# A change to a kernel

A Trainium2 kernel in raw Bass. Each change is traced through the code before it is run; then its result is given, and at the end why.

## The inputs

From the reference program:

~~~python
D_MODEL = 1024
BATCH = 1
SEQ = 512
DEPTH = 2
MEM_LEN = 256
N_BRANCH = 4
CHUNK = 64
EPS = 1e-6
MLSTM_HEADS = 4
MLSTM_HD = D_MODEL // (N_BRANCH * MLSTM_HEADS)
MLSTM_W = MLSTM_HEADS * MLSTM_HD
CONV_WIDTH = 4
GLA_HEADS = 4
GLA_DK = D_MODEL // (2 * N_BRANCH * GLA_HEADS)
GLA_DV = D_MODEL // (N_BRANCH * GLA_HEADS)
GLA_QK_W = GLA_HEADS * GLA_DK
GLA_V_W = GLA_HEADS * GLA_DV
GLA_RANK = 16
GLA_TAU = 16.0
S5_GROUP = 16
S5_GROUPS = D_MODEL // (N_BRANCH * S5_GROUP)
S5_W = S5_GROUPS * S5_GROUP
S5_STATE = 64
S5_DT_MIN = 0.001
S5_DT_MAX = 0.1
HGRN_HEADS = 4
HGRN_DK = D_MODEL // (N_BRANCH * HGRN_HEADS)
HGRN_W = HGRN_HEADS * HGRN_DK
XATTN_HEADS = 4
XATTN_HD = D_MODEL // XATTN_HEADS
MLP_HIDDEN = 4 * D_MODEL
MIX_SPLIT_WIDTHS = (
    MLSTM_W, MLSTM_W, MLSTM_W, MLSTM_HEADS, MLSTM_HEADS, MLSTM_W,
    GLA_QK_W, GLA_QK_W, GLA_V_W, GLA_RANK, GLA_V_W,
    S5_W,
    HGRN_W, HGRN_W, HGRN_W, HGRN_W,
    N_BRANCH * D_MODEL,
)
~~~

The reference program's inputs, by name, type and shape:

~~~text
x: float32 [1, 512, 1024]
mem: float32 [1, 256, 1024]
norm_mix: float32 [2, 1024]
w_in: float32 [2, 1024, 7192]
mlstm_conv_w: float32 [2, 4, 512]
mlstm_conv_b: float32 [2, 512]
mlstm_i_bias: float32 [2, 4]
mlstm_f_bias: float32 [2, 4]
mlstm_norm: float32 [2, 256]
gla_w_a2: float32 [2, 16, 128]
gla_b_a: float32 [2, 128]
gla_norm: float32 [2, 256]
s5_lam_re: float32 [2, 16, 64]
s5_lam_im: float32 [2, 16, 64]
s5_b_re: float32 [2, 16, 64, 16]
s5_b_im: float32 [2, 16, 64, 16]
s5_c_re: float32 [2, 16, 16, 64]
s5_c_im: float32 [2, 16, 16, 64]
s5_d: float32 [2, 16, 16]
s5_log_step: float32 [2, 16]
s5_w_glu: float32 [2, 256, 512]
s5_b_glu: float32 [2, 512]
hgrn_lb_logits: float32 [2, 256]
hgrn_norm: float32 [2, 256]
w_branch: float32 [2, 4, 256, 1024]
w_out: float32 [2, 1024, 1024]
norm_xattn: float32 [2, 1024]
norm_mem: float32 [2, 1024]
xattn_w_q: float32 [2, 1024, 1024]
xattn_w_kv: float32 [2, 1024, 2048]
xattn_w_o: float32 [2, 1024, 1024]
norm_mlp: float32 [2, 1024]
mlp_w1: float32 [2, 1024, 4096]
mlp_w2: float32 [2, 4096, 1024]
norm_final: float32 [1024]
~~~

## The kernel

This version passes the check below. Parts that the changes do not touch are left out, as marked.

~~~python
from contextlib import ExitStack
import numpy as np
import concourse.bass as bass
from concourse import mybir
F32 = mybir.dt.float32
F32R = mybir.dt.float32r
I32 = mybir.dt.int32
ALU = mybir.AluOpType
ACT = mybir.ActivationFunctionType
P = 128
D = 1024
KC = D // P
# ... lines 13 to 15 left out
CH = 64
NCH = SEQ // CH
TT = SEQ // P
EPS = 1e-6
HD = 64
# ... lines 21 to 56 left out
def shape_constants():
# ... lines 58 to 74 left out
    both = np.zeros((P, 2, 256), np.float32)
# ... lines 76 to 83 left out
    pick = np.zeros((P, 36), np.float32)
# ... lines 85 to 92 left out
    tt = t[None, :]
# ... lines 94 to 117 left out
UNIT, UNITS = {}, []
for _name, _kind in BLOCKS:
    UNIT[_name] = len(UNITS)
    UNITS += [(_name, n) for n in range(4 if _kind == "full" else 1)]
NUNIT = len(UNITS)
# ... lines 123 to 128 stand in the diff
def is_last(u):
    name, part = UNITS[u]
    return part == units_of(name) - 1
# ... lines 132 to 135 left out
PER_LAYER = dict(
# ... lines 137 to 139 left out
    mlstm_mkt_done=2, mlstm_mkv_done=1, mlstm_mo_done=4, s5_ct_done=1, s5_bt_done=4, s5_kk_done=1, s5_w_done=1,
    s5_y_done=2, s5_glu_done=4, attn_sc_done=4, attn_pt_done=8, attn_o_done=8, rstd_ready=8, hi_ready=24,
# ... lines 142 to 148 stand in the diff
    gl_diff=13, gl_picked=10, gl_x=6, mlstm_cv_ready=4, mlstm_v1=3, gl_kdecay_ready=1, gl_state_ready=2,
    mlstm_ib_ready=4, mlstm_mex_v=2, mlstm_matt_ready=2, mlstm_mkt_ready=2, mlstm_ms_ready=2, mlstm_mh_ready=2,
# ... lines 151 to 154 left out
def build(nc, ins, out):
# ... lines 156 to 161 left out
    with ctx:
# ... lines 163 to 191 left out
        SM = sb("small", [P, 64])
        R = lambda a, n=1: YR[:, 8 + a:8 + a + n, :]
# ... lines 194 to 198 left out
        Rf = lambda a, n: flat(R(a, n))
# ... lines 200 to 203 left out
        ones64, neg_mask, reset = const("ones"), const("neg"), const("reset")
# ... lines 205 to 208 left out
        def of_layer(s, count):
            return s, count + now[0] * PER_LAYER[s.name]
# ... lines 211 to 213 left out
        def first_unit(name):
            return now[0] * NUNIT + UNIT[name]
        G = [[ctx.enter_context(nc.psum_tensor(f"gemm{s}{b}", [P, 512], F32)) for b in range(2)] for s in range(2)]
        MIX = ctx.enter_context(nc.psum_tensor("mix", [P, 4 * 512], F32))
        M = [MIX[:, 512 * b:512 * b + 512] for b in range(4)]
# ... lines 219 to 235 left out
        head_sq, head_ms, head_rs = sem("head_squares"), sem("head_means"), sem("head_factors")
# ... lines 237 to 247 left out
        class Mixer:
            def __init__(self, pre, tiles, dk, q, k, v, g, gr, e, xx, att, kt, state, o, sq, gscale, oscale, norm):
# ... lines 250 to 265 left out
                self.within, self.kd_ready = sem(pre + "_within_chunks"), sem(pre + "_kdecay_ready")
# ... lines 267 to 277 left out
        hg = Mixer("hg", 2, HD, 4, 2, 6, 0, 8, 10, 14, 18, 20, 22, 10, 12, 1.0, 0.5, "hgrn_norm")
# ... lines 279 to 281 left out
        MV = Rf(5, 2).rearrange("p (t c) -> p t c", t=TT)
# ... lines 283 to 285 left out
        def ones_and_values(rows, t, h):
            one, v = 512 * (8 + 4) + 64, 512 * (8 + 5) + t * BW + HD * h
# ... lines 288 to 294 stand in the diff
        MQT, MEM_E = R(10, 2), R(12, 2)
        MDA, MOO, MSQ = R(20, 2), R(18, 2), R(22, 2)
        MC = (HD ** -0.5) / 4.0
# ... lines 298 to 305 stand in the diff
        BT = Rf(8, 4).rearrange("p (t r s) -> p t r s", t=8, r=2)
        U4 = YR[:, 5:7, :].rearrange("p a b -> p (a b)").rearrange("p (t n) -> p t n", t=8)
        KST = Rf(16, 2).rearrange("p (j t c) -> p j t c", j=S5_T, t=8)
        SW = [Rf(20 + 2 * n, 2).rearrange("p (t n) -> p t n", t=8) for n in range(2)]
        TB = [PHASES[:, 1024 * n:1024 * n + 1024].rearrange("p (t n) -> p t n", t=8) for n in range(2)]
        SZ = [Rf(4, 2), Rf(6, 2)]
        ST = [Rf(12, 2), Rf(14, 2), Rf(18, 2)]
# ... lines 313 to 325 left out
        ss = {n: sem("s5_" + n) for n in s_names}
# ... lines 327 to 339 left out
        RC, RN = SM[:, 24:28], SM[:, 28:32]
        AST = PS[:, 0:8, :].rearrange("p a b -> p (a b)").rearrange("p (n t) -> p n t", n=4)
# ... lines 342 to 360 left out
            def do(ins, s=None):
                s = chain if s is None else s
                count[s.name] = count.get(s.name, 0) + 1
                ins.then_inc(s, 1)
                eng.wait_ge(s, count[s.name])
# ... lines 366 to 376 left out
        def _(sp):
            sp.dma_start(CO[:, 0:P], consts[:, 0:P]).then_inc(p_x[0], 16)
            for t in range(TT):
                sp.dma_start(R(2 * t, 2).rearrange("p a b -> p (a b)"), x[0, t * P:(t + 1) * P, :]).then_inc(p_x[t], 16)
                if t == 0:
                    sp.wait_ge(p_vec, 1)
                    sp.dma_start(Rf(24, 1)[0:KC, 0:P], norm_mix[0].rearrange("(a b) -> a b", b=P)).then_inc(p_x[0], 16)
# ... lines 384 to 420 left out
            for L in range(DEPTH):
                now[0] = L
                for unit, (name, part) in enumerate(UNITS):
# ... lines 424 to 497 left out
                    if (name, part) == ("branch2_3", 0):
                        sp.wait_ge(p_out, 16)
                        sp.wait_ge(*of_layer(at["base_free"], 1))
                        sp.dma_start(Rf(28, 4), mem_scratch).then_inc(at["mem_base_in"], 16)
# ... lines 502 to 515 left out
        def _(pe):
            def mm(o, w, a, start=True, stop=True):
                return pe.matmul(o, w, a, start=start, stop=stop, skip_group_check=True)
# ... lines 519 to 566 left out
            def norm(n):
                pe.wait_ge(*of_layer(sq_used, 7 * n + 7))
                mm(M[3][:, :], mean_w, NS).then_inc(ms_done, 1)
# ... lines 570 to 583 left out
            def scores(m, l):
                if l == 0:
# ... lines 586 to 588 left out
                    else:
                        pe.wait_ge(*of_layer(head_rs, 4))
# ... lines 591 to 599 left out
                for h in range(4):
                    rows = slice(m.dk * (h % m.per), m.dk * (h % m.per) + m.dk)
                    base = (h // m.per) * SEQ
                    for c in range(NCH):
                        at_ = m.score_cols(h) + (c // 2) * CH
# ... lines 605 to 617 left out
            def state_in(m):
# ... lines 619 to 622 left out
                for h in range(4):
                    r0 = m.dk * (h % m.per)
                    for c in range(NCH):
                        p0 = 64 * (c % 2)
                        at_ = (h // m.per) * 256 + (c // 2) * HD
# ... lines 628 to 630 left out
            def outputs(m):
                pe.wait_ge(*of_layer(m.s_ready, 2))
                for j in range(2):
                    for t in range(TT):
                        for a in range(2):
                            part = slice(64 * a, 64 * a + 64)
                            for h in (2 * j, 2 * j + 1):
                                rows = slice(64 * (h % 2), 64 * (h % 2) + 64)
                                at_ = m.place(h, t)
                                i = mm(M[2 * a + j][rows, t * CH:(t + 1) * CH], m.V[part, t, HD * h:HD * h + HD], m.att[part, at_:at_ + CH], start=t == 0, stop=False)
                    i.then_inc(m.within, 1)
                for j in range(2):
                    pe.wait_ge(*of_layer(m.within, j + 1))
                    for c in range(1, NCH):
                        for h in (2 * j, 2 * j + 1):
                            rows = slice(64 * (h % 2), 64 * (h % 2) + 64)
                            jt, r0 = h // m.per, m.dk * (h % m.per)
                            at_ = (c // 2) * CH
                            i = mm(M[2 * (c % 2) + j][rows, at_:at_ + CH], m.S[r0:r0 + m.dk, jt, c - 1, :],
                                   m.Q[r0:r0 + m.dk, jt * SEQ + c * CH:jt * SEQ + (c + 1) * CH], start=False, stop=True)
# ... lines 651 to 657 stand in the diff
                gemm(f"gate{n}_{c}", *H)
            def gate_parts(n, c):
                return parts(f"gate{n}_{c}", *H)
            def branch_gemm(n, c):
                if c == 0:
                    pe.wait_ge(*of_layer(y_ready, 2 * BRANCH_NO[n] + 2))
                y = YB[BRANCH_AT[n]]
                gemm(f"branch{n}_{c}", lambda k: y[0][:, k, :], lambda k: y[1][:, k, :])
# ... lines 666 to 670 left out
            def params(l):
                pe.wait_ge(p_x[1] if l else p_rows, 16 * 22 if l else 16 * 23)
                pe.transpose(M[l][:, 0:P], Rf(24 + l, 1)[:, 0:P], ident).then_inc(p_pe, 1)
# ... lines 674 to 685 left out
            pe.transpose(G[0][0][:, 0:P], Rf(24, 1)[:, 0:P], ident).then_inc(p_pe, 1)
# ... lines 687 to 694 left out
            for L in range(DEPTH):
# ... lines 696 to 730 left out
                mm(M[3][0:36, :], const("if_sel"), NT).then_inc(narrow_pe, 1)
                pe.wait_ge(*of_layer(params_in, 16 * 8))
                mm(M[2][:, :], WA2[:, :], NT).then_inc(narrow_pe, 1)
# ... lines 734 to 793 left out
                pe.wait_ge(*of_layer(ms["stack_ready"], 3))
# ... lines 795 to 797 left out
                pe.wait_ge(*of_layer(head_rs, 8))
                pe.wait_ge(*of_layer(ms["rows_split"], 2))
                for j in range(2):
                    mm(M[1 + j][:, :], pair_sel[:, 0, j, :], AROWS).then_inc(ms["ib_done"], 1)
                    if j:
                        pe.wait_ge(*of_layer(ms["rows_out"], 1))
                    mm(M[3 if j == 0 else 0][:, :], pair_sel[:, 1, j, :], AROWS).then_inc(ms["aw_done"], 1)
                branch_gemm(1, 0)
                gate_gemm(1, 1)
                pe.wait_ge(*of_layer(ms["ib_ready"], 4))
                pe.wait_ge(*of_layer(ms["rows_out"], 3))
                pe.wait_ge(*of_layer(ms["rows_split"], 4))
                for hp in range(2):
                    for j in range(2):
                        i = mm(M[hp][:, j * 256:j * 256 + 256], head_sel[:, 2 * j + hp, :, :], BROWS)
                    i.then_inc(ms["mex_mqk_done"], 1)
                for h in range(4):
                    rows = slice(64 * (h % 2), 64 * (h % 2) + 64)
                    for c in range(NCH):
                        tok = slice(c * CH, c * CH + CH)
                        at_ = (h // 2) * 256 + (c // 2) * CH
                        i = mm(M[2 + h % 2][64 * (c % 2):64 * (c % 2) + 64, at_:at_ + CH], MQK[2 + h // 2][rows, tok], MQK[h // 2][rows, tok])
                i.then_inc(ms["mex_mqk_done"], 1)
                branch_gemm(1, 1)
                pe.wait_ge(*of_layer(ms["mex_v"], 2))
                for j in range(2):
                    for t in range(TT):
                        i = pe.transpose(M[j][:, t * P:(t + 1) * P], MQK[2 + j][:, t * P:(t + 1) * P], ident)
                    i.then_inc(ms["mkt_done"], 1)
                gate_gemm(1, 2)
                pe.wait_ge(*of_layer(ms["mkt_ready"], 2))
                pe.wait_ge(*of_layer(ms["matt_ready"], 2))
                pe.wait_ge(*of_layer(values_ready, VALUES_AT["mlstm"]))
                for h in range(4):
                    rows = slice(64 * (h % 2), 64 * (h % 2) + 64)
                    for c in range(NCH):
                        p0 = 64 * (c % 2)
                        bank = M[2 * (c % 2) + h // 2]
                        at_ = (c // 2) * 128
                        w = MKT[p0:p0 + 64, c // 2, h // 2, h % 2, :]
                        i = mm(bank[rows, at_:at_ + 128].rearrange("p (a s) -> p a s", a=2), w, ones_and_values(slice(p0, p0 + 64), c // 2, h))
# ... lines 839 to 861 stand in the diff
                branch_gemm(0, 0)
                pe.wait_ge(*of_layer(ss["cp_ready"], 2))
# ... lines 864 to 867 left out
                pe.wait_ge(*of_layer(head_rs, 12))
# ... lines 869 to 876 stand in the diff
                pe.wait_ge(*of_layer(ss["ct_ready"], 1))
                kk = M[0][:, 0:256].rearrange("p (t c) -> p t c", t=8)
                for f in range(2):
                    for t in range(4 * f, 4 * f + 4):
                        for u in range(S5_T):
# ... lines 882 to 889 stand in the diff
                pe.wait_ge(*of_layer(ss["u_ready"], 2))
                pe.wait_ge(*of_layer(ss["bt_ready"], 4))
                pe.wait_ge(*of_layer(ss["kk_ready"], 6))
                pe.wait_ge(*of_layer(ss["u4_in"], 16 * 16))
                for t in range(8):
                    for r in range(2):
                        at_ = (2 * (t // 4) + r) * S5_N
                        for a in range(2):
                            half = slice(64 * a, 64 * a + 64)
                            i = mm(M[t % 4][half, at_:at_ + S5_N], BT[:, t, r, half], U4[:, t, :])
                i.then_inc(ss["w_done"], 1)
                rest(block)
                branch_gemm(0, 2)
                gate_gemm(0, 3)
                branch_gemm(0, 3)
                gate_gemm(2, 0)
                gate_gemm(2, 1)
                pe.wait_ge(*of_layer(ss["cl_ready"], 1))
                pe.wait_ge(*of_layer(ss["x_ready"], 1))
                for f in range(2):
                    for j in range(S5_T):
                        for what in range(3):
                            for i4 in range(4):
                                t, r = 4 * f + i4, what - 1
                                rows = slice(32 * i4, 32 * i4 + 32)
                                if what == 0:
                                    mm(M[f][rows, j * S5_N:(j + 1) * S5_N], KST[:, j, t, :], U4[:, t, :], start=j == 0, stop=False)
# ... lines 917 to 1038 left out
        def _(act):
            do = chained(act, a_chain)
            eps, one = SM[:, 63:64], SM[:, 62:63]
            fed = [0]
            def feed(upto):
                for u in range(fed[0], min(upto, ALL_UNITS)):
                    act.wait_ge(raw_in[u % RING], COME[u])
                    raw, hi, _ = unit_at(u)
                    act.activation(hi, raw, ACT.Copy).then_inc(split_hi, 1)
                fed[0] = max(fed[0], min(upto, ALL_UNITS))
# ... lines 1049 to 1084 left out
            def values_out(name, dst):
                for b, bank, free in banks(name):
# ... lines 1087 to 1089 left out
                    act.nop().then_inc(free, 1)
# ... lines 1091 to 1106 left out
            def gate(n, c):
                s, used = psum_set(f"gate{n}_{c}")
                feed_past(f"gate{n}_{c}")
                t = GATE_AHEAD.get((n, c), TH)
                for b in range(2):
                    act.wait_ge(gemm_done[s], 2 * used + b + 1)
                    if t is TH:
                        act.wait_ge(*of_layer(th_used, th_n[0] - {(2, 3): 5, (0, 2): 3}.get((n, c), 1)))
                    do(act.activation(t[:, b, :], G[s][b][:, :], ACT.Tanh, scale=0.5), th_ready)
                    act.nop().then_inc(gemm_free[s], 1)
                    th_n[0] += 1
            def level_exp(m, l):
                act.wait_ge(*of_layer(m.d_ready, 2 * l))
                do(act.activation(m.E[l % 2], m.E[l % 2], ACT.Exp, scale=m.gscale), m.e_ready)
# ... lines 1121 to 1128 left out
            def head_out(m):
                for j in range(2):
                    act.wait_ge(*of_layer(m.o_done, j + 1))
                    for a in range(2):
                        chunks = lambda ap: ap[:, j, :].rearrange("p (t a c) -> p t a c", a=2, c=CH)[:, :, a, :]
                        bank = M[2 * a + j][:, 0:256].rearrange("p (t c) -> p t c", t=TT)
                        do(act.activation(chunks(m.O), bank, ACT.Copy, scale=m.oscale))
                        do(act.activation(chunks(m.SQ), bank, ACT.Square, scale=m.oscale), head_sq if a else None)
            def head_rstd(n, sq):
# ... lines 1138 to 1144 stand in the diff
                for j in range(2):
                    act.wait_ge(*of_layer(y_act, 2 * no + j + 1))
                    do(act.activation(YB[BRANCH_AT[n]][0][:, j, :], YSRC[n][:, j, :], ACT.Copy, scale=0.5), y_hi)
            YSRC = {3: hg.O, 1: gl.O, 0: MOO, 2: YS}
# ... lines 1149 to 1168 left out
            for L in range(DEPTH):
# ... lines 1170 to 1182 left out
                for b, bank, free in banks("r_f"):
                    do(act.activation(hg.E[0][:, b * SEQ:(b + 1) * SEQ], bank[:, :], ACT.Copy), hg.gate_in)
                    do(act.activation(hg.E[1][:, b * SEQ:(b + 1) * SEQ], bank[:, :], ACT.Abs))
                    act.nop().then_inc(free, 1)
# ... lines 1187 to 1207 left out
                if L == 0:
                    for n in range(4):
                        act.wait_ge(p_pe, 12 + n)
                        do(act.activation(YR[:, n, :], M[n][:, :], ACT.Copy), p_act if n == 3 else None)
# ... lines 1212 to 1217 stand in the diff
                do(act.activation(LP[32:36, :], M[3][32:36, :], ACT.Identity, bias=colr("if_bias", 0, slice(32, 36))))
                act.wait_ge(*of_layer(narrow_pe, 3))
                do(act.activation(R(30)[:, 0, :], M[2][:, :], ACT.Identity, bias=col("gla_b_a")), gl.gate_in)
                do(act.activation(R(31)[:, 0, :], M[2][:, :], ACT.Abs, bias=col("gla_b_a")), gl.gate_in)
# ... lines 1222 to 1231 stand in the diff
                level_exp(hg, 6)
                gate(3, 0)
                decays(hg)
                kt_copy(hg)
                for b, bank, free in banks("m_q"):
                    do(act.activation(CIN[:, b, 3:515], bank[:, :], ACT.Copy), ms["cin_ready"])
                    act.nop().then_inc(free, 1)
# ... lines 1239 to 1247 left out
                for b, bank, free in banks("m_k"):
                    do(act.activation(CIN[:, 2 + b, 3:515], bank[:, :], ACT.Copy), ms["cin_ready"])
                    act.nop().then_inc(free, 1)
# ... lines 1251 to 1254 left out
                for b, bank, free in banks("m_v"):
                    do(act.activation(MV[:, 2 * b:2 * b + 2, :], bank[:, :].rearrange("p (t c) -> p t c", t=2), ACT.Copy), values_ready)
                    act.nop().then_inc(free, 1)
                level_exp(gl, 2)
                for b, bank, free in banks("m_o"):
                    do(act.activation(MO[b], bank[:, :], ACT.Tanh, scale=0.5))
                    act.nop().then_inc(free, 1)
                level_exp(gl, 3)
                level_exp(gl, 4)
# ... lines 1264 to 1269 stand in the diff
                    do(act.activation(MTHG[j], MQK[j], ACT.Tanh, scale=0.5), ms["mth_ready"])
                gate(3, 2)
                kt_copy(gl)
                gate(3, 3)
                r32 = slice(32, 36)
                act.preload_act_table_set(LOG_SET)
                do(act.activation(R(21)[r32, 0, :], LP[r32, :], ACT.Abs))
# ... lines 1277 to 1297 left out
                for b, bank, free in banks("s_u"):
                    do(act.activation(UU[:, b, :].rearrange("p (j n) -> p j n", j=S5_T), bank[:, :].rearrange("p (n j) -> p j n", j=S5_T),
                                      ACT.Copy), ss["u_ready"])
                    act.nop().then_inc(free, 1)
                feed_past("gate1_0")
                act.wait_ge(*of_layer(ms["aw_done"], 1))
                do(act.activation(flat(MAW), M[0][:, 0:256], ACT.Copy), ms["rows_out"])
                gate(1, 0)
                act.wait_ge(*of_layer(y_ready, 4))
                for j in range(2):
                    act.wait_ge(*of_layer(ms["aw_done"], 2 + j))
                    do(act.activation(MEM_E[:, j, :], M[3 if j == 0 else 0][:, :], ACT.Copy), ms["rows_out"])
# ... lines 1310 to 1332 stand in the diff
                act.preload_act_table_set(EXP_SET)
                gate(0, 1)
                act.wait_ge(*of_layer(ss["ct_done"], 1))
                do(act.activation(CT[:, 0, :], M[0][:, 0:256], ACT.Copy))
                do(act.activation(CT[:, 1, :], M[0][:, 256:512], ACT.Copy, scale=-1.0), ss["ct_ready"])
# ... lines 1338 to 1386 left out
                def exponentials(h, ts=range(TT)):
# ... lines 1388 to 1390 left out
                    for t in ts:
                        do(act.activation(PB[h % 2][:, t, :], score_pair(h)[t // 2][:, (t % 2) * 256:(t % 2) * 256 + 256], ACT.Exp,
                                          scale=RC[:, t:t + 1], bias=AST[:, 1, h * 4 + t:h * 4 + t + 1],
# ... lines 1394 to 1457 left out
        def _(dve):
            do = chained(dve, v_chain)
            def tt(o, a, b, op, s=None):
                do(dve.tensor_tensor(o, a, b, op), s)
# ... lines 1462 to 1466 left out
            def stt(o, a, sc, b, op0, op1, s=None):
                do(dve.scalar_tensor_tensor(out=o, in0=a, scalar=sc, in1=b, op0=op0, op1=op1), s)
# ... lines 1469 to 1488 left out
            def gate_out(name, dst, s=None):
                st, used = psum_set(name)
                for b in range(2):
# ... lines 1492 to 1494 left out
                    dve.nop().then_inc(gemm_free[st], 1)
            def merge(n, c):
                s, used = psum_set(f"branch{n}_{c}")
                for b in range(2):
                    th_n[0] += 1
                    dve.wait_ge(*of_layer(th_ready, th_n[0]))
                    dve.wait_ge(gemm_done[s], 2 * used + b + 1)
                    k = 2 * c + b
                    if n == 3:
                        stt(MG[:, k, :], TH[:, b, :], 1.0, G[s][b][:, :], ALU.add, ALU.mult, th_used)
                        dve.nop().then_inc(gemm_free[s], 1)
                    else:
                        t = GATE_AHEAD.get((n, c), TH)
                        stt(t[:, b, :], t[:, b, :], 1.0, G[s][b][:, :], ALU.add, ALU.mult)
                        dve.nop().then_inc(gemm_free[s], 1)
                        tt(MG[:, k, :], MG[:, k, :], t[:, b, :], ALU.add, th_used)
            def ends(m):
                return m.Gc.rearrange("p (c t) -> p c t", t=CH)[:, :, CH - 1:CH]
            def level_diff(m, l):
                w = LEVELS[l]
                if l >= 3:
                    dve.wait_ge(*of_layer(m.x_ready, l - 2))
                g = m.Gc.rearrange("p (n a c) -> p n a c", a=2, c=w)
                e = m.E[l % 2].rearrange("p (n a c) -> p n a c", a=2, c=w)
                n = m.W // (2 * w)
                mid = g[:, :, 0, w - 1:w].to_broadcast([P, n, w])
                tt(e[:, :, 0, :], mid, g[:, :, 0, :], ALU.subtract, m.d_ready)
                tt(e[:, :, 1, :], g[:, :, 1, :], mid, ALU.subtract, m.d_ready)
            def level_mul(m, l):
                w = LEVELS[l]
                dve.wait_ge(*of_layer(m.e_ready, l))
                if l >= 3:
                    dve.wait_ge(*of_layer(m.lev_done, l - 1))
                v = lambda ap: ap.rearrange("p (n a c) -> p n a c", a=2, c=w)
                e, xx, k, q = v(m.E[l % 2]), v(m.X[l % 2]), v(m.K), v(m.Q)
                if m.J == 1:
                    if l == 1:
                        tt(KEYS[l % 2], m.E[l % 2], m.K, ALU.mult)
                    else:
                        tt(v(KEYS[l % 2])[:, :, 0, :], e[:, :, 0, :], k[:, :, 0, :], ALU.mult)
                    of_chunk = lambda ap: ap.rearrange("p (n s) c -> p n s c", s=CH // (2 * w))
                    late = m.X[l % 2].rearrange("p (n h s c) -> p n h s c", h=2, s=CH // (2 * w), c=w)
                    for h in range(2):
                        stt(late[:, :, h, :, :], of_chunk(e[:, :, 1, :]), const("in_pair")[:, h:h + 1], of_chunk(q[:, :, 1, :]), ALU.mult,
                            ALU.mult, m.x_ready if h else None)
                    return
                tt(xx[:, :, 0, :], e[:, :, 0, :], k[:, :, 0, :], ALU.mult)
                tt(xx[:, :, 1, :], e[:, :, 1, :], q[:, :, 1, :], ALU.mult, m.x_ready)
            def pick(m, l):
                dve.wait_ge(*of_layer(m.lev_done, l + 1))
                if m.J == 1:
                    w = LEVELS[l]
                    if l == 0:
                        att = m.att.rearrange("p (j t h c) -> p j t h c", j=2, t=TT, h=2)
                        for b in range(4):
                            do(dve.copy_predicated(att[:, b // 2, :, b % 2, :], bc(LM[:, l, :], 1, TT),
                                                   M[b][:, 0:256].rearrange("p (n c) -> p n c", c=CH)), m.picked)
                        return
                    b = pair_bank(l)
                    dst = m.att.rearrange("p (n s a c) -> p n s a c", n=16, a=2, c=w)[:, :, :, 1, :]
                    src = MIX[:, 512 * b:512 * b + 1024].rearrange("p (n c) -> p n c", n=16)[:, :, 0:CH // 2]
                    mask = LM[:, l, :].rearrange("p (s a c) -> p s a c", a=2, c=w)[:, :, 1, :]
                    do(dve.copy_predicated(dst, bc(mask, 1, 16), src.rearrange("p n (s c) -> p n s c", c=w)), m.picked)
                    return
                w = 512
                for b in range(2):
                    bank = m.score_bank(l, b)
                    r = lambda ap: ap.rearrange("p (n c) -> p n c", c=CH)
                    if l == 0:
                        do(dve.copy_predicated(r(m.att[:, b * w:(b + 1) * w]), bc(LM[:, l, :], 1, w // CH), r(bank[:, 0:w])), m.picked)
                        continue
                    dst = m.att[:, b * w:(b + 1) * w].rearrange("p (n s a c) -> p n s a c", n=w // CH, a=2, c=LEVELS[l])[:, :, :, 1, :]
                    src = r(bank[:, 0:w])[:, :, 0:CH // 2].rearrange("p n (s c) -> p n s c", c=LEVELS[l])
                    mask = LM[:, l, :].rearrange("p (s a c) -> p s a c", a=2, c=LEVELS[l])[:, :, 1, :]
                    do(dve.copy_predicated(dst, bc(mask, 1, w // CH), src), m.picked)
# ... lines 1570 to 1590 left out
            def branch_out(n, o, rs, order, gain, gate):
                for j in range(2):
                    dve.wait_ge(*of_layer(head_rs, 4 * order + 2 * j + 2))
# ... lines 1594 to 1596 left out
            def y_low(n, o):
                for j in range(2):
                    dve.wait_ge(*of_layer(y_hi, 2 * BRANCH_NO[n] + j + 1))
                    b = YB[BRANCH_AT[n]]
                    stt(b[1][:, j, :], o[:, j, :], 0.5, b[0][:, j, :].bitcast(F32), ALU.mult, ALU.subtract, y_ready)
            def conv(j):
                dve.wait_ge(*of_layer(ms["cin_ready"], j + 1))
                ts(MQK[j], CIN[:, j, 3:515], col("mlstm_conv_w", 12 + j), col("mlstm_conv_b", j), ALU.mult, ALU.add)
                for k in range(3):
                    stt(MQK[j], CIN[:, j, k:k + SEQ], col("mlstm_conv_w", 4 * k + j), MQK[j], ALU.mult, ALU.add,
                        ms["cv_ready"] if k == 2 else None)
# ... lines 1608 to 1613 stand in the diff
            do(dve.memset(WA2[:, :], 0.0))
            dve.wait_ge(p_pe, 1)
# ... lines 1616 to 1626 left out
            for L in range(DEPTH):
# ... lines 1628 to 1673 left out
                if L == 0:
                    dve.wait_ge(p_act, 6)
                    for n, name in enumerate(("hg_c0", "hg_c1")):
# ... lines 1677 to 1682 stand in the diff
                tt(pr(2), im_, pr(0), ALU.mult)
                ts(pr(5), pr(2), 1.0 / (2 * PI), None, ALU.mult)
                ts(pr(5), pr(5), 12582912.0, None, ALU.add)
                ts(pr(5), pr(5), 12582912.0, None, ALU.subtract)
# ... lines 1687 to 1696 stand in the diff
                pick(hg, 1)
                level_diff(hg, 4)
                gate_out("g_r", gl.GR)
                level_mul(hg, 3)
                pick(hg, 2)
                level_diff(hg, 5)
# ... lines 1703 to 1799 left out
                for n, (r, a) in enumerate(((24, 0), (28, 64))):
                    dve.wait_ge(*of_layer(ms["stack_ready"], 4 + n))
# ... lines 1802 to 1821 left out
                dve.wait_ge(*of_layer(ms["stack_ready"], 3))
# ... lines 1823 to 1826 left out
                for j in range(2):
                    dve.wait_ge(*of_layer(ms["ib_done"], j + 1))
                    tt(MQT[:, j, :], MQK[j], M[1 + j][:, :], ALU.mult)
                    do(dve.tensor_copy(MDEC[:, j, :], ck(M[1 + j][:, :])[:, :, CH - 1]), ms["ib_ready"])
                do(dve.nop(), ms["ib_ready"])
                do(dve.nop(), ms["ib_ready"])
                for a in range(2):
                    dve.wait_ge(*of_layer(ms["stack_ready"], 1 + a))
                    rows, low = slice(64 * a, 64 * a + 4), slice(64 * a + 32, 64 * a + 36)
                    halves = lambda ap: ap.rearrange("p (t c) -> p t c", c=CH)
# ... lines 1837 to 1839 left out
                dve.wait_ge(*of_layer(ms["rows_out"], 1))
                for hp in range(2):
                    for j in range(2):
                        o = MATT[:, hp, j * 256:(j + 1) * 256].rearrange("p (t c) -> p t c", t=TT)
                        a = MAW[:, :, 2 * j + hp:2 * j + hp + 1].to_broadcast([P, TT, CH])
                        tt(o, a, bc(neg_mask, 1, TT), ALU.add)
# ... lines 1846 to 1853 stand in the diff
                    tt(MATT[:, hp, :], MATT[:, hp, :], M[2 + hp][:, :], ALU.mult, ms["matt_ready"])
                merge(1, 1)
                for j in range(2):
                    dve.wait_ge(*of_layer(ms["mkt_done"], j + 1))
                    w = MAW[:, :, 32 + 2 * j:34 + 2 * j].unsqueeze(3).to_broadcast([P, TT, 2, HD])
                    tt(MKT[:, :, j, :, :], M[j][:, :].rearrange("p (t b v) -> p t b v", t=TT, b=2), w, ALU.mult, ms["mkt_ready"])
# ... lines 1860 to 1869 left out
                dve.wait_ge(*of_layer(ms["mkv_done"], 1))
# ... lines 1871 to 1885 left out
                            ts(R(24 + r)[:, 0, f * P + 64 * a:f * P + 64 * a + 64], CRI[:, r, f, :], parity[:, a:a + 1], None, ALU.mult,
                               s=ss["cp_ready"] if (f, a) == (1, 1) else None)
# ... lines 1888 to 1897 stand in the diff
                    dve.wait_ge(*of_layer(ss["xp_zero"], r + 1))
                    one_, two = (Rf(at_ + 2 * n, 1).rearrange("p (u t h) -> p u t h", u=S5_T, t=8) for n in range(2))
                    tt(one_, pw(0), bx(BRI[:, r]), ALU.mult)
                    tt(two, pw(1), bx(BRI[:, 1 - r]), ALU.mult)
                    for a in range(2):
                        rows = slice(64 * a, 64 * a + 64)
                        tt(XP[rows, r, :, :, 16 * a:16 * a + 16], one_[rows], two[rows], ALU.add if r else ALU.subtract,
                           ss["xp_ready"] if a else None)
                inputs(0, 10)
                branch_out(0, MOO, MSQ, 2, "mlstm_norm",
                           lambda j: stt(MOO[:, j, :], MO[j], 1.0, MOO[:, j, :], ALU.add, ALU.mult, y_act))
# ... lines 1909 to 1914 stand in the diff
                do(dve.tensor_copy(KST[64:128, 1], kk[0:64]), ss["kk_ready"])
# ... lines 1916 to 1922 stand in the diff
                tt(t1, pj(0), cx(0), ALU.mult)
                tt(t2, pj(1), cx(1), ALU.mult)
                tt(CL[:, 0], t1, t2, ALU.add)
# ... lines 1926 to 1950 left out
                for f in range(2):
                    dve.wait_ge(*of_layer(ss["sq"], f + 1))
# ... lines 1953 to 1967 left out
                for c in range(4):
                    s, used = psum_set(f"branch2_{c}")
                    for b in range(2):
# ... lines 1971 to 1976 left out
                        dve.nop().then_inc(gemm_free[s], 1)
# ... lines 1978 to 1988 left out
                def residual(name, norm=None):
# ... lines 1990 to 1993 left out
                    for b in range(2):
                        dve.wait_ge(gemm_done[s], 2 * used + b + 1)
                        tt(X[:, 2 * c + b, :], X[:, 2 * c + b, :], G[s][b][:, :], ALU.add, x_ready)
                        dve.nop().then_inc(gemm_free[s], 1)
# ... lines 1998 to 2028 left out
                def keys_low(c):
                    s = psum_set(f"kv{c}")[0]
                    for b in range(2):
# ... lines 2032 to 2034 left out
                        dve.nop().then_inc(gemm_free[s], 1)
                def queries_low(c):
                    s = psum_set(f"q{c}")[0]
                    for b in range(2):
# ... lines 2039 to 2041 left out
                        dve.nop().then_inc(gemm_free[s], 1)
                def values_low(c):
                    s = psum_set(f"kv{4 + c}")[0]
                    for b in range(2):
# ... lines 2046 to 2048 left out
                        dve.nop().then_inc(gemm_free[s], 1)
# ... lines 2050 to 2083 left out
                def up(q):
                    for c in range(4):
                        s, used = psum_set(f"up{q}_{c}")
                        for b in range(2):
# ... lines 2088 to 2091 left out
                            dve.nop().then_inc(gemm_free[s], 1)
# ... lines 2093 to 2112 left out
            for t in range(TT):
                dve.wait_ge(p_pe, PRO_PE + (3 if t == TT - 1 else 1))
                dve.tensor_scalar(R(2 * t + 1)[:, 0, :], FB[t][1][:, :], SM[:, 32 + t:33 + t], None, ALU.mult).then_inc(p_vec, 1)
# ... lines 2116 to 2135 left out
~~~

## The check

Each version is built for the chip and then run in the instruction-level simulator with its race detector on. The run must end, and the outputs must be finite and agree with the reference within bounds. A version can fail by a data race, a semaphore race, a deadlock, NaN or inf, wrong values, a read of memory that it has not written, or a refusal by the build. The simulator fills memory that was never written with NaN and refuses most reads of bytes that still belong to an earlier tile.

## Change 1, to the kernel above

~~~diff
--- before.py
+++ after.py
@@ -123,6 +123,7 @@
 RING = 9
 UW = 2 * BW
 LEAD = 5
+TINY = 1e-37
 U4_AFTER = [("branch0_1", 0), ("gate0_2", 0), ("gate0_2", 1), ("gate0_2", 2)]
 def units_of(name):
     return 1 if name.startswith("branch") else 4
@@ -142,7 +143,7 @@
     hg_gate_in=4, hg_kq_ready=1, s5_sin_in=2, th_ready=38, values_ready=10, gl_kq_ready=2, gl_gate_in=3, narrow_in=32, narrow_vector=2, narrow_tensor=3,
     hg_exp=8, hg_kt_ready=2, mlstm_cin_ready=4, s5_sin_ready=1, head_squares=6, head_factors=12, y_hi=8, gl_exp=8,
     mlstm_mth_ready=4, mlstm_a1=2, gl_kt_ready=1, s5_u_ready=2, mlstm_stack_ready=5, mlstm_rows_split=4, mlstm_rows_out=5,
-    mlstm_mex_ready=1, mlstm_mbd_ready=1, s5_xp_zero=2, s5_ct_ready=2, s5_bt_ready=4, s5_sq=2, s5_tanh=2,
+    mlstm_mex_ready=1, mlstm_within=4, s5_xp_zero=2, s5_ct_ready=2, s5_bt_ready=4, s5_sq=2, s5_tanh=2,
     s5_val_ready=2, mghi_ready=8, attn_mm_hi=8, sq_ready=24, attn_kqv_hi=24, attn_kt_ready=8, attn_q_ready=8, attn_vm_ready=8,
     attn_p_exp=16, attn_pt_hi=8, attn_pt_ready=8, attn_ohi_ready=8, up_relu=32, up_hi=32, hx_ready=8, h_ready=24, hg_decay_ready=5,
     th_used=38, hg_diff=13, s5_prm=1, hg_picked=14, hg_x=6, hg_kdecay_ready=1, hg_state_ready=2, y_act=8, y_ready=8,
@@ -288,7 +289,7 @@
             return WORK[rows, one:2 * v - one].rearrange("p (a s) -> p a s", a=2)[:, :, 0:64]
         MQK = [R(a)[:, 0, :] for a in (9, 0, 1, 2)]
         MTHG = [R(16 + j)[:, 0, :] for j in range(4)]
-        MBD = Rf(14, 4).rearrange("p (h t s) -> p h t s", h=4, t=TT)
+        chunks_of = lambda ap, a: ap.rearrange("p (t a c) -> p t a c", a=2, c=CH)[:, :, a, :]
         MATT = Rf(18, 2).rearrange("p (b c) -> p b c", b=2)
         MKT = Rf(20, 2).rearrange("p (t j b v) -> p t j b v", t=TT, j=2, b=2)
         MS = [Rf(a, 2)[:, 0:7 * 128].rearrange("p (c v) -> p c v", c=7) for a in (22, 28)]
@@ -298,8 +299,8 @@
         MAW = Rf(32, 1)[:, 0:256].rearrange("p (t c) -> p t c", t=TT)
         MDEC = SM[:, 0:16].rearrange("p (j c) -> p j c", j=2)
         m_names = ("cin_ready", "cv_ready", "mth_ready", "a1", "v1", "aw_done", "rows_out",
-                   "ib_done", "ib_ready", "mex_mqk_done", "mex_v", "mex_ready", "matt_ready", "mbd_ready",
-                   "mkt_done", "mkt_ready", "mkv_done", "ms_ready", "mo_done", "mh_ready", "stack_ready", "rows_split")
+                   "ib_done", "ib_ready", "mex_mqk_done", "mex_v", "mex_ready", "matt_ready",
+                   "mkt_done", "mkt_ready", "mkv_done", "ms_ready", "within", "mo_done", "mh_ready", "stack_ready", "rows_split")
         ms = {n: sem("mlstm_" + n) for n in m_names}
         XP = Rf(0, 4).rearrange("p (r t u c) -> p r u t c", r=2, u=S5_T, t=8)
         CL = Rf(0, 4).rearrange("p (r j t c) -> p r j t c", r=2, j=S5_T, t=8)
@@ -651,7 +652,7 @@
                     i.then_inc(m.o_done, 1)
             def head_norm(n, sq):
                 for j in range(2):
-                    pe.wait_ge(*of_layer(head_sq, 2 * n + j + 1))
+                    pe.wait_ge(*(of_layer(ms["mh_ready"], j + 1) if n == 2 else of_layer(head_sq, 2 * n + j + 1)))
                     mm(M[2 + j][:, :], head_mean, sq[:, j, :]).then_inc(head_ms, 1)
             H = (lambda k: Hhi[:, k, :], lambda k: Hlo[:, k, :])
             def gate_gemm(n, c):
@@ -839,23 +840,33 @@
                 i.then_inc(ms["mkv_done"], 1)
                 branch_gemm(1, 2)
                 gate_gemm(1, 3)
-                pe.wait_ge(*of_layer(ms["mbd_ready"], 1))
+                pe.wait_ge(*of_layer(ms["matt_ready"], 2))
                 pe.wait_ge(*of_layer(ms["ms_ready"], 2))
-                halves = [(hp, slice(64 * hp, 64 * hp + 64)) for hp in range(2)]
-                for part in (1, 0):
+                def memory_out(part):
+                    n = 1 - part
                     for j in range(2):
+                        if part == 0:
+                            pe.wait_ge(*of_layer(ms["rows_out"], 4 + j))
                         for t in range(TT):
-                            for hp, rows in halves:
-                                h = 2 * j + hp
-                                w = MV[:, t, HD * h:HD * h + HD] if part == 0 else ones64
-                                mm(M[2 * part + j][rows, t * P:(t + 1) * P], w, MBD[:, hp * 2 + j, t, :], start=t == 0, stop=False)
+                            for a in range(2):
+                                keys = slice(64 * a, 64 * a + 64)
+                                for hp in range(2):
+                                    rows, h = slice(64 * hp, 64 * hp + 64), 2 * j + hp
+                                    w = MV[keys, t, HD * h:HD * h + HD] if part == 0 else ones64[keys]
+                                    at_ = j * 256 + t * CH
+                                    i = mm(M[2 * a + j][rows, t * CH:(t + 1) * CH], w, MATT[keys, hp, at_:at_ + CH], start=t == 0, stop=False)
+                        i.then_inc(ms["within"], 1)
                     for j in range(2):
+                        pe.wait_ge(*of_layer(ms["within"], 2 * n + j + 1))
                         for c in range(1, NCH):
-                            for hp, rows in halves:
-                                i = mm(M[2 * part + j][rows, c * CH:(c + 1) * CH], MS[j][rows, c - 1, 64 - 64 * part:128 - 64 * part],
+                            for hp in range(2):
+                                rows = slice(64 * hp, 64 * hp + 64)
+                                i = mm(M[2 * (c % 2) + j][rows, (c // 2) * CH:(c // 2 + 1) * CH], MS[j][rows, c - 1, 64 - 64 * part:128 - 64 * part],
                                        MQT[rows, j, c * CH:(c + 1) * CH], start=False, stop=True)
                         i.then_inc(ms["mo_done"], 1)
+                memory_out(1)
                 branch_gemm(1, 3)
+                memory_out(0)
                 gate_gemm(0, 0)
                 head_norm(2, MSQ)
                 gate_gemm(0, 1)
@@ -869,8 +880,9 @@
                 for n in range(4):
                     r, t0 = n // 2, 4 * (n % 2)
                     pe.wait_ge(*of_layer(ss["xp_ready"], r + 1))
-                    if n >= 3:
-                        pe.wait_ge(*of_layer(ss["bt_ready"], n - 2))
+                    if n == 3:
+                        branch_gemm(0, 1)
+                        pe.wait_ge(*of_layer(ss["bt_ready"], 1))
                     for t in range(4):
                         i = pe.transpose(M[1 + n % 3][:, t * P:(t + 1) * P], flat(XP[:, r, :, t0 + t, :]), ident)
                     i.then_inc(ss["bt_done"], 1)
@@ -882,8 +894,6 @@
                             for r in range(2):
                                 i = mm(kk[32 * u:32 * u + 32, t, :], XP[:, r, u, t, :], CT[:, r, 32 * t:32 * t + 32],
                                        start=r == 0, stop=r == 1)
-                    if f == 0:
-                        branch_gemm(0, 1)
                 i.then_inc(ss["kk_done"], 1)
                 block = gate_parts(0, 2)
                 some(block, 2)
@@ -1138,7 +1148,7 @@
                 act.preload_act_table_set(LOG_SET)
                 for j in range(2):
                     act.wait_ge(*of_layer(head_ms, 2 * n + j + 1))
-                    do(act.activation(sq[:, j, :], M[2 + j][:, :], ACT.Ln, bias=eps), head_rs)
+                    do(act.activation(sq[:, j, :], M[2 + j][:, :], ACT.Ln, bias=SM[:, 60:61] if n == 2 else eps), head_rs)
                     do(act.activation(sq[:, j, :], sq[:, j, :], ACT.Exp, scale=-0.5), head_rs)
             def y_split(n):
                 no = BRANCH_NO[n]
@@ -1212,6 +1222,8 @@
                 for b, bank, free in banks("g_qk"):
                     do(act.activation(gl.Q if b == 0 else gl.K, bank[:, :], ACT.Copy), gl.kq_ready)
                     act.nop().then_inc(free, 1)
+                level_exp(hg, 1)
+                level_exp(hg, 2)
                 feed(first_unit("g_r") + LEAD)
                 act.wait_ge(*of_layer(narrow_pe, 2))
                 do(act.activation(LP[0:4, :], M[3][0:4, :], ACT.Identity, bias=colr("if_bias", 0, slice(0, 4))))
@@ -1222,10 +1234,8 @@
                 act.preload_act_table_set(LOG_SET)
                 do(act.activation(R(31)[:, 0, :], R(31)[:, 0, :], ACT.Exp, scale=-1.0))
                 do(act.activation(R(31)[:, 0, :], R(31)[:, 0, :], ACT.Ln, bias=one), gl.gate_in)
-                level_exp(hg, 1)
-                level_exp(hg, 2)
+                level_exp(hg, 3)
                 tanh_out("g_r")
-                level_exp(hg, 3)
                 level_exp(hg, 4)
                 tanh_out("r_g")
                 level_exp(hg, 5)
@@ -1264,6 +1274,7 @@
                 level_exp(gl, 5)
                 level_exp(gl, 6)
                 gate(3, 1)
+                feed(first_unit("branch3_2") + 1)
                 decays(gl)
                 for j in range(4):
                     act.wait_ge(*of_layer(ms["cv_ready"], j + 1))
@@ -1310,23 +1321,21 @@
                 gate(1, 1)
                 act.wait_ge(*of_layer(ms["mex_v"], 2))
                 do(act.activation(flat(MATT), flat(MATT), ACT.Exp), ms["mex_ready"])
-                act.wait_ge(*of_layer(ms["matt_ready"], 2))
-                av = MATT.rearrange("p b (j t c) -> p (b j) t c", j=2, t=TT)
-                for a in range(2):
-                    rows = slice(64 * a, 64 * a + 64)
-                    do(act.activation(MBD[rows, :, :, 64 * a:64 * a + 64], av[rows], ACT.Copy))
-                do(act.nop(), ms["mbd_ready"])
                 gate(1, 2)
-                gate(1, 3)
-                for j in range(2):
-                    act.wait_ge(*of_layer(ms["mo_done"], j + 1))
-                    do(act.activation(MDA[:, j, :], M[2 + j][:, :], ACT.Abs, scale=MC), ms["rows_out"])
-                act.wait_ge(*of_layer(ms["mo_done"], 4))
                 for n in range(2):
                     do(act.activation(R(2 * n, 2), bc(reset, 1, 2), ACT.Copy, scale=0.0), ss["xp_zero"])
-                for j in range(2):
-                    act.wait_ge(*of_layer(ms["mh_ready"], j + 1))
-                    do(act.activation(MSQ[:, j, :], MOO[:, j, :], ACT.Square), head_sq)
+                gate(1, 3)
+                for j in range(2):
+                    act.wait_ge(*of_layer(ms["mo_done"], j + 1))
+                    for a in range(2):
+                        do(act.activation(chunks_of(MDA[:, j, :], a), M[2 * a + j][:, 0:256].rearrange("p (t c) -> p t c", t=TT), ACT.Abs, scale=MC),
+                           ms["rows_out"] if a else None)
+                for j in range(2):
+                    act.wait_ge(*of_layer(ms["mo_done"], 3 + j))
+                    for a in range(2):
+                        bank = M[2 * a + j][:, 0:256].rearrange("p (t c) -> p t c", t=TT)
+                        do(act.activation(chunks_of(MOO[:, j, :], a), bank, ACT.Copy, scale=MC))
+                        do(act.activation(chunks_of(MSQ[:, j, :], a), bank, ACT.Square, scale=MC), head_sq if a else None)
                 gate(0, 0)
                 head_rstd(2, MSQ)
                 y_split(0)
@@ -1608,6 +1617,7 @@
             now[0] = 0
             do(dve.memset(R(24, 2)[:, :, 0:P], 0.0), p_vec)
             do(dve.memset(SM[:, 61:62], PI / 2))
+            do(dve.memset(SM[:, 60:61], TINY))
             do(dve.memset(SM[:, 62:63], 1.0))
             do(dve.memset(SM[:, 63:64], EPS))
             do(dve.memset(PS[:, :, :], 0.0))
@@ -1677,6 +1687,10 @@
                         stt(PTA[:, 1, PROW[name]:PROW[name] + 2], PS[:, 22 + n, 0:2], 0.0, PS[:, 20 + n, 0:2], ALU.min, ALU.subtract)
                 pr = lambda n: PS[:, n, :]
                 re_, im_ = PTA[:, now[0], PROW["s5_lam_re"]:PROW["s5_lam_re"] + 8], PTA[:, now[0], PROW["s5_lam_im"]:PROW["s5_lam_im"] + 8]
+                pick(hg, 0)
+                level_mul(hg, 1)
+                level_mul(hg, 2)
+                level_diff(hg, 3)
                 dve.wait_ge(*of_layer(params_in, 16 * 8))
                 dve.wait_ge(*of_layer(ss["sin_in"], 1))
                 tt(pr(1), re_, pr(0), ALU.mult)
@@ -1687,10 +1701,6 @@
                 stt(pr(2), pr(5), -6.28125, pr(2), ALU.mult, ALU.add)
                 stt(pr(2), pr(5), -(2 * PI - 6.28125), pr(2), ALU.mult, ALU.add)
                 ts(pr(2), pr(2), PI, -PI, ALU.min, ALU.max, s=ss["prm"])
-                pick(hg, 0)
-                level_mul(hg, 1)
-                level_mul(hg, 2)
-                level_diff(hg, 3)
                 dve.wait_ge(*of_layer(gl.gate_in, 3))
                 stt(R(30)[:, 0, :], R(30)[:, 0, :], 0.0, R(31)[:, 0, :], ALU.min, ALU.subtract)
                 do(dve.tensor_tensor_scan(gl.Gc, reset, R(30)[:, 0, :], 0.0, ALU.mult, ALU.add))
@@ -1846,8 +1856,6 @@
                 for hp in range(2):
                     dve.wait_ge(*of_layer(ms["mex_mqk_done"], hp + 1))
                     tt(MATT[:, hp, :], M[hp][:, :], MATT[:, hp, :], ALU.add, ms["mex_v"])
-                do(dve.memset(MBD[0:64, :, :, 64:128], 0.0))
-                do(dve.memset(MBD[64:128, :, :, 0:64], 0.0))
                 dve.wait_ge(*of_layer(ms["mex_ready"], 1))
                 dve.wait_ge(*of_layer(ms["mex_mqk_done"], 3))
                 for hp in range(2):
@@ -1888,10 +1896,11 @@
                 for j in range(2):
                     dve.wait_ge(*of_layer(ms["rows_out"], 4 + j))
                     tt(MDA[:, j, :], MDA[:, j, :], MEM_E[:, j, :], ALU.max)
-                    do(dve.reciprocal(MDA[:, j, :], MDA[:, j, :]))
-                    dve.wait_ge(*of_layer(ms["mo_done"], 3 + j))
-                    stt(MOO[:, j, :], M[j][:, :], MC, MDA[:, j, :], ALU.mult, ALU.mult, ms["mh_ready"])
+                    stt(MDA[:, j, :], MDA[:, j, :], EPS, MDA[:, j, :], ALU.mult, ALU.mult)
                 merge(1, 3)
+                for j in range(2):
+                    dve.wait_ge(*of_layer(head_sq, 5 + j))
+                    tt(MSQ[:, j, :], MSQ[:, j, :], MDA[:, j, :], ALU.add, ms["mh_ready"])
                 pw = lambda n: PW[:, n, 0:S5_T, :].unsqueeze(3).to_broadcast([P, S5_T, 8, 16])
                 bx = lambda ap: ap.unsqueeze(1).to_broadcast([P, S5_T, 8, 16])
                 def inputs(r, at_):
@@ -1909,6 +1918,7 @@
                 inputs(1, 20)
                 merge(0, 0)
                 do(dve.memset(Rf(16, 2), 0.0))
+                merge(0, 1)
                 dve.wait_ge(*of_layer(ss["kk_done"], 1))
                 kk = M[0][:, 0:256].rearrange("p (t c) -> p t c", t=8)
                 do(dve.tensor_copy(KST[:, 3], kk), ss["kk_ready"])
@@ -1916,7 +1926,6 @@
                 for d in range(3):
                     do(dve.tensor_copy(KST[32 * d + 32:32 * d + 64, 2], kk[32 * d:32 * d + 32]), ss["kk_ready"])
                 do(dve.tensor_copy(KST[96:128, 0], kk[0:32]), ss["kk_ready"])
-                merge(0, 1)
                 t1, t2 = (a.rearrange("p (j t c) -> p j t c", j=S5_T, t=8) for a in T4)
                 pj = lambda n: PW[:, n, 1:S5_T + 1, :].unsqueeze(3).to_broadcast([P, S5_T, 8, 32])
                 cx = lambda n: CT[:, n, :].rearrange("p (t c) -> p t c", t=8).unsqueeze(1).to_broadcast([P, S5_T, 8, 32])
~~~

### Trace

1. The hunks in order.
- `TINY = 1e-37` is a new constant.
- `mlstm_mbd_ready` becomes `mlstm_within=4`.
- `MBD` (R14 to R17) goes and `chunks_of` comes. The semaphore names follow.
- `head_norm(2)` waits on `mh_ready` instead of `head_sq`.
- PE `memory_out(1)`, `branch_gemm(1,3)`, `memory_out(0)` replace one loop. They use M[0..3], MATT, MV, MS, MQT, `within` and `mo_done`.
- `branch_gemm(0,1)` moves before the n=3 transposes.
- `head_rstd(2)` takes its bias from SM[:,60:61].
- ACT runs `level_exp(hg,1)` and `(hg,2)` before its narrow reads, and 3 before `tanh_out("g_r")`.
- A `feed` up to `branch3_2` is added.
- ACT zeroes XP earlier and produces MDA, MOO and MSQ from half banks.
- DVE writes `TINY`, moves four hg calls ahead of the S5 parameters, drops the MBD memsets, adds EPS·MDA² to MSQ, and moves `merge(0,1)`.

2. Counts. `memory_out(1)` has n=0. Its first loop raises `within` to 1 and 2, and its second waits for 1 and 2 and raises `mo_done` to 1 and 2. `memory_out(0)` has n=1, so `within` goes to 3 and 4 and `mo_done` to 3 and 4. This matches `mlstm_within=4` and `mlstm_mo_done=4`. `rows_out` is 1 from MAW, 3 after MEM_E, then 4 and 5 from MDA with `if a`. `head_sq` rises once per j, to 5 and 6, and `mh_ready` to 1 and 2. All agree with the table.

3. Shapes. Scores land at M[2+h%2][64*(c%2)..., (h//2)*256+(c//2)*64]. So MATT[keys a, hp, j*256+t*64] holds chunk c=2t+a of head 2j+hp. The first loop writes M[2a+j][rows of hp, t*64...]. The second writes M[2*(c%2)+j] at (c//2)*64: c=1 is a=1,t=0; c=4 is a=0,t=2; c=7 is a=1,t=3. Chunk 0 gets no state, as before. `chunks_of` puts (t,a) back in token order, so the indices are right.

4. Are the has_written bits right? For j=0,a=0,t=0, hp=0 starts on partitions 0 to 63 and hp=1 on 64 to 127. The Trainium skill's PSUM page says a start clears the bank in the quadrants written, so the two clears are separate. t=1..3 find clear bits and overwrite, and the state terms then add. In the first loop one bank sees one row tile a. The second loop's row tile hp goes to another quadrant pair, and `within` comes between the loops. In the state loop hp=0 and hp=1 share a bank with different row tiles but disjoint quadrants; the page's measured collision is on one bank × quadrant.

5. Part 0 reuses the banks. ACT reads M[0] and M[2] for MDA j=0 and then raises `rows_out` to 4. PE waits for that before its j=0 writes, and for 5 before M[1] and M[3]. `head_norm(2)` writes M[2] after `mh_ready` 1, which follows `head_sq` 5, which follows ACT's last read of M[2]. M[3] follows the same way. The XP transposes into M[1] come after `head_rs` 12, past all of ACT's reads.

6. Does writing MOO destroy MATT? Both are R18 and R19, and MATT is no longer copied away. ACT writes MOO[:,0] after `mo_done` 3. That increment sits in the second loop, after all MATT readers of both j. The TensorE page says matmuls complete in program order, so the reads are over. MSQ (R22, R23) lies on MS[0]; its last reader is the j=0 state loop, which raises `mo_done` 3 itself. MS[1] is at R28. MDA (R20, R21) lies on MKT, read before `mkv_done`. `inputs(0,10)` overwrites R10, part of MQT, after DVE has waited for `head_sq` 6, which implies `mo_done` 4.

7. XP is zeroed after `gate(1,2)`. R0 to R2 are MQK[1..3]. Their PE readers, the score matmuls and the `mkt_done` transposes, precede `gate_gemm(1,2)`, whose `gemm_done` ACT waited for. DVE's read of MQK[1] for MQT precedes `mex_v` 2, also waited for. The printed aliases show no later reader of R3, though lines 1860 to 1885 are left out.

8. Is there a cycle around `branch_gemm(1,3)`? ACT now waits for `mo_done` 3, behind branch1_3 on PE, so that unit must be fed by `gate(1,3)`. `feed_past` is left out. RING=9 against four units plus LEAD=5 fits a feed that reaches beyond the next block. DVE finishes its MDA work before `merge(1,3)`, which needs only branch1_3. ACT's MDA needs only `mo_done` 1 and 2. No cycle shows.

9. `branch_gemm(0,1)` now precedes `bt_done` 4. It needs its fed unit and a free set, and `gate(0,1)` on ACT precedes the CT copies. If ACT fed branch0_1 only after copying the fourth BT part, it would hang. The deciding lines, 1338 onward and `feed_past`, are unseen; with a lead of five past gate0_1 the unit is fed. `merge(0,1)` before `kk_done` needs only that gemm. The n=3 wait for `bt_ready` 1 remains, so M[1] stays guarded.

10. Arithmetic. The old form was h = MC·num/d, normalised by 1/sqrt(mean h² + EPS). Multiplying through by d gives MC·num/sqrt(mean(MC·num)² + EPS·d²). d is equal over a head's 64 rows, so `head_mean` carries EPS·d² through. MDA becomes EPS·d² and is added once. 1e-37 is a normal fp32 number and keeps Ln off zero. SM column 60 is written at DVE's start, and no printed slice overlaps it. No operand breaks an engine rule: ACT reads PSUM and writes SBUF, and the stt is all SBUF.

11. hg levels. DVE's `pick(hg,0)`, `level_mul(hg,1)` and `level_mul(hg,2)` need `lev_done` 1 and `e_ready` 1 and 2; ACT gives `e_ready` 1 and 2 after the g_qk copies, before waiting on `narrow_pe`. `level_exp(hg,3)` needs `level_diff(hg,3)`, which now precedes the parameter wait. No cycle follows.

12. Was the old order protecting M[2] and M[3]? ACT formerly read the narrow results there before exp 1. A PE level-1 score into those banks was thus ordered through `e_ready` and `x_ready`. Now exp 1 and 2 come first. Whether PE waits explicitly, and which banks `score_bank(1,b)` gives, lies in left-out lines. This stays open as a possible data race.

13. The extra feed to `branch3_2` needs nine-slot ring space, freed by PE work; the order of BLOCKS is left out, and nothing printed makes it block.

14. Weighing. The rewritten mLSTM output closes on counts, banks and lifetimes. The riskiest new access is ACT's write of MOO over MATT, closed by `mo_done` 3 after all MATT matmuls. Left over are the narrow reads against hg level 1 (race) and, less likely, a feed hang. No printed line establishes either, so the forecast leans to a pass.

Verdict before the run: it passes the check (chance of passing: 60 in 100).

### Result

The version passed the check. It also gave the right result on a Trainium2 chip.

## Why change 1 passed

A near version failed with a data race:

~~~text
PsumBankConflict: PSUM bank conflict (core 0): PE WRITE(mix) and the earlier Activation READ(mix) both use PSUM bank 6, partitions 0-31, and nothing orders them: the earlier instruction is Activation instruction #280 and engine PE is only synchronized with Activation instructions through #279.
Prior Instruction I-16384 : ACT Activation wait:S[head_squares]>=5 out=[dt.float32@work_set+13376:[[20992, 128], [128, 4], [1, 64]]] in=[dt.float32@mix_set+1024:[[2048, 128], [1, 256]], 0, 0.03125, 0] func=ActivationFunctionType.Copy  update:S[scalar_steps]++1
[cut]
~~~

From that version to this one:

~~~diff
--- before.py
+++ after.py
@@ -862,5 +862,5 @@
                             for hp in range(2):
                                 rows = slice(64 * hp, 64 * hp + 64)
-                                i = mm(M[2 * (c % 2) + j][rows, (c // 2) * CH:(c // 2 + 1) * CH], MS[j][rows, c - 1, 64 * part:64 * part + 64],
+                                i = mm(M[2 * (c % 2) + j][rows, (c // 2) * CH:(c // 2 + 1) * CH], MS[j][rows, c - 1, 64 - 64 * part:128 - 64 * part],
                                        MQT[rows, j, c * CH:(c + 1) * CH], start=False, stop=True)
                         i.then_inc(ms["mo_done"], 1)
@@ -900,4 +900,5 @@
                 pe.wait_ge(*of_layer(ss["u_ready"], 2))
                 pe.wait_ge(*of_layer(ss["bt_ready"], 4))
+                pe.wait_ge(*of_layer(ss["kk_ready"], 6))
                 pe.wait_ge(*of_layer(ss["u4_in"], 16 * 16))
                 for t in range(8):
@@ -914,5 +915,4 @@
                 gate_gemm(2, 0)
                 gate_gemm(2, 1)
-                pe.wait_ge(*of_layer(ss["kk_ready"], 6))
                 pe.wait_ge(*of_layer(ss["cl_ready"], 1))
                 pe.wait_ge(*of_layer(ss["x_ready"], 1))
@@ -1335,6 +1335,6 @@
                     for a in range(2):
                         bank = M[2 * a + j][:, 0:256].rearrange("p (t c) -> p t c", t=TT)
+                        do(act.activation(chunks_of(MOO[:, j, :], a), bank, ACT.Copy, scale=MC))
                         do(act.activation(chunks_of(MSQ[:, j, :], a), bank, ACT.Square, scale=MC), head_sq if a else None)
-                        do(act.activation(chunks_of(MOO[:, j, :], a), bank, ACT.Copy, scale=MC))
                 gate(0, 0)
                 head_rstd(2, MSQ)
~~~

The easiest place to break is the handover of M[2] from ACT to `head_norm(2)`. PE now waits only on `mh_ready`. DVE raises that after `dve.wait_ge(*of_layer(head_sq, 5 + j))`, so `head_sq` must mean that ACT has finished every read of the bank. It does here. For each `a` the `Copy` into MOO comes first, and the `Square` carrying `head_sq if a else None` is last. `do` also makes ACT wait for the `Copy` before the `Square`.

The near version had the two lines swapped. For j=0, a=1 the `Square` raised `head_sq` to 5, and the `Copy` then read M[2]. The message shows that read: `wait:S[head_squares]>=5`, input `mix_set+1024` (1024 = 2 × 512, so M[2]), `func=ActivationFunctionType.Copy`, instruction #280, with PE synchronized only through #279. It does not name the PE write. Likely this is the `head_mean` matmul into `M[2 + j]` at j=0, whose chain covers the `Square` and not the `Copy`.

The deciding rule is that an increment orders only work finished before it. The message states this case, and the PSUM page calls two engines on one bank × quadrant a collision. The near version on a chip: not run.

The trace in hindsight. The forecast was right. Step 5 decided it: `mh_ready` 1 follows `head_sq` 5, "which follows ACT's last read of M[2]". That is true, but the step does not quote the `Copy`-before-`Square` order that makes it true, and step 14 names MOO over MATT as the riskiest access instead. Two statements are too narrow: step 8 says that `merge(1,3)` "needs only branch1_3", and step 9 says that `merge(0,1)` "needs only that gemm". The printed `merge` also waits for `th_ready`, which ACT raises in `gate(1, 3)` and `gate(0, 1)`. ACT runs the first before its MDA reads and the second before its wait for `ct_done`, so the outcome is unchanged. Steps 7, 8, 9, 12 and 13 leaned on left-out lines or on a guess about feeding. The pass settles that no hang arises from the feeds or the moved `branch_gemm(0,1)`, and that the detector saw no race on the narrow reads of step 12. The chip's right result supports the values; it does not by itself prove that no race is possible there.

To carry over. When a wait is replaced by a semaphore that a chain of engines passes on, check that the first increment sits on the last instruction reading the PSUM bank or comes once that read has finished, especially where two reads of that bank stand side by side and only one carries the increment.
